# A change to a kernel

A Trainium2 kernel in raw Bass. Each change is traced through the code before it is run; then its result is given, and at the end why.

## The inputs

From the reference program:

~~~python
D_MODEL = 1024
BATCH = 1
SEQ = 256
DEPTH = 2
EPS = 1e-6
HEAD_DIM = 64
ROPE_THETA = 10000.0
BLOCK = 128
SWA_HEADS = 8
SWA_KV_HEADS = 2
SWA_WINDOW = BLOCK
DSA_HEADS = 8
DSA_KV_HEADS = 2
IDX_HEADS = 4
IDX_DIM = 64
DSA_TOPK = 256
RET_HEADS = 4
RET_KEY_DIM = 64
RET_VAL_DIM = 128
RET_CHUNK = 128
POOL_WINDOWS = (2, 4, 8, 16)
POOL_GROUP_DIM = 128
N_BRANCH = 4
BRANCH_WIDTH = 512
MEM_LEN = 256
X_HEADS = 4
X_HEAD_DIM = D_MODEL // X_HEADS
D_FF = (7 * D_MODEL) // 2
N_EXPERTS = 8
TOP_K = 2
IN_SIZES = (
    SWA_HEADS * HEAD_DIM, SWA_KV_HEADS * HEAD_DIM, SWA_KV_HEADS * HEAD_DIM,
    DSA_HEADS * HEAD_DIM, DSA_KV_HEADS * HEAD_DIM, DSA_KV_HEADS * HEAD_DIM,
    IDX_HEADS * IDX_DIM, IDX_DIM, IDX_HEADS,
    RET_HEADS * RET_KEY_DIM, RET_HEADS * RET_KEY_DIM, RET_HEADS * RET_VAL_DIM, RET_HEADS * RET_VAL_DIM,
    len(POOL_WINDOWS) * POOL_GROUP_DIM,
    N_BRANCH * D_MODEL,
)
D_IN = sum(IN_SIZES)
kernel_name = "hybrid_gated_parallel_mixer_block"
def setup_inputs(seed: int = 0) -> dict:
    key = jax.random.key(seed)
    ks = jax.random.split(key, 24)
    f32 = jnp.float32
    n_dense = (DEPTH + 1) // 2
    n_moe = DEPTH // 2
    n_pool = len(POOL_WINDOWS)
    xw = X_HEADS * X_HEAD_DIM
    def dense(k, shape, fan_in):
        return jax.random.normal(k, shape, f32) * (fan_in ** -0.5)
    def gain(k, shape, scale=0.02):
        return 1.0 + scale * jax.random.normal(k, shape, f32)
    return {
        "x": jax.random.normal(ks[0], (BATCH, SEQ, D_MODEL), f32),
        "mem": jax.random.normal(ks[1], (BATCH, MEM_LEN, D_MODEL), f32),
        "positions": jnp.arange(SEQ, dtype=jnp.int32)[None, :]
        + jax.random.randint(ks[2], (BATCH, 1), 0, 1024, dtype=jnp.int32),
        "norm_mix": gain(ks[3], (DEPTH, D_MODEL)),
        "w_in": dense(ks[4], (DEPTH, D_MODEL, D_IN), D_MODEL),
        "attn_sink": 0.5 * jax.random.normal(ks[5], (DEPTH, SWA_HEADS), f32),
        "w_branch": dense(ks[6], (DEPTH, N_BRANCH, BRANCH_WIDTH, D_MODEL), BRANCH_WIDTH),
        "w_out": dense(ks[7], (DEPTH, D_MODEL, D_MODEL), D_MODEL),
        "pool_w": dense(ks[8], (DEPTH, n_pool, POOL_GROUP_DIM, POOL_GROUP_DIM), POOL_GROUP_DIM),
        "pool_scale": gain(ks[9], (DEPTH, n_pool * POOL_GROUP_DIM), 0.1),
        "norm_cross": gain(ks[10], (DEPTH, D_MODEL)),
        "norm_mem": gain(ks[11], (DEPTH, D_MODEL)),
        "w_xq": dense(ks[12], (DEPTH, D_MODEL, xw), D_MODEL),
        "w_xkv": dense(ks[13], (DEPTH, D_MODEL, 2 * xw), D_MODEL),
        "w_xo": dense(ks[14], (DEPTH, xw, D_MODEL), xw),
        "norm_ffn": gain(ks[15], (DEPTH, D_MODEL)),
        "dense_w_gu": dense(ks[16], (n_dense, D_MODEL, 2 * D_FF), D_MODEL),
        "dense_w_down": dense(ks[17], (n_dense, D_FF, D_MODEL), D_FF),
        "router_w": dense(ks[18], (n_moe, D_MODEL, N_EXPERTS), D_MODEL),
        "moe_w_gu": dense(ks[19], (n_moe, N_EXPERTS, D_MODEL, 2 * D_FF), D_MODEL),
        "moe_w_down": dense(ks[20], (n_moe, N_EXPERTS, D_FF, D_MODEL), D_FF),
        "norm_final": gain(ks[21], (D_MODEL,)),
    }
def setup_inputs(seed=0):
    import zlib
    import numpy as np
    out = dict(_drawn_inputs(seed))
    spreads = {}
    factors = {'attn_sink': 4.372, 'norm_cross': 2.667, 'norm_final': 2.747}
    for name, (base, spread) in spreads.items():
        noise = np.random.default_rng([zlib.crc32(name.encode()), seed]).standard_normal(out[name].shape)
        drawn = base * np.exp(spread * noise) if base else spread * noise
        out[name] = __import__('jax').numpy.asarray(drawn.astype(out[name].dtype))
    for name, factor in factors.items():
        out[name] = (out[name] * factor).astype(out[name].dtype)
    return out
~~~

## The kernel

This version passes the check below. Parts that the changes do not touch are left out, as marked.

~~~python
import math
from contextlib import ExitStack
import numpy as np
import concourse.bass as bass
from concourse import mybir
F32 = mybir.dt.float32
F32R = mybir.dt.float32r
I32 = mybir.dt.int32
U32 = mybir.dt.uint32
ALU = mybir.AluOpType
ACT = mybir.ActivationFunctionType
AX = mybir.AxisListType
P = 128
EPS = 1e-6
ROPE_THETA = 10000.0
HEAD_DIM = 64
# ... lines 17 to 30 left out
SLOTS = 6
CYCLE = 6
LEAD = 5
# ... lines 34 to 36 left out
UNIT = 512
XUNITS = 4
XW = [1024, 1024, 1024, 512]
# ... lines 40 to 44 left out
def plan_chunks():
# ... lines 46 to 48 left out
        for half in range(2):
# ... lines 50 to 55 left out
    order = []
    for c in chunks:
        if c.name in ("pu", "xo0"):
            pair = by_name["idx" if c.name == "pu" else "xo1"]
            order += [(c, 0), (pair, 0), (c, 1), (pair, 1)]
        elif c.name not in ("idx", "xo1"):
            order += [(c, i) for i in range(c.blocks)]
    for n, (c, i) in enumerate(order):
# ... lines 64 to 73 stand in the diff
    def at(self, turn, step):
        return turn * len(self.steps) + (self.steps.index(step) + 1)
GROUPS = ["a0", "a1", "b0", "b1"]
def plan_job():
    order = [(w, 0, i) for w in "gu" for i in range(pieces(0))]
# ... lines 79 to 100 left out
def build(nc, x_in, mem_in, positions, norm_mix, w_in, attn_sink, w_branch, w_out, pool_w, pool_scale,
          norm_cross, norm_mem, w_xq, w_xkv, w_xo, norm_ffn, dense_w_gu, dense_w_down, router_w,
          moe_w_gu, moe_w_down, norm_final, out):
    DEPTH, D = norm_mix.shape
    T = x_in.shape[1]
# ... lines 106 to 119 stand in the diff
    assert len(DENSE) == FFN_BLOCKS and sum(XW) == F and 2 * max(XW) <= 4 * UNIT
    assert len(JOB) % CYCLE == 0 and len(JOB) % EXPERT_LO == 0
    assert MIX_BLOCKS % CYCLE == 0 and FFN_BLOCKS % CYCLE == 0 and CYCLE == SLOTS
    SMALL = [small_uses(layer) for layer in range(DEPTH)]
    small_bank = [{name: i % 4 for i, name in enumerate(uses)} for uses in SMALL]
    ctx = ExitStack()
    with ctx:
# ... lines 127 to 132 left out
        def sem(name):
            return ctx.enter_context(nc.semaphore(name))
# ... lines 135 to 137 left out
        stat0 = sb("stat0", [P, 2, 8, T], F32R)
        stat1 = sb("stat1", [P, 2, 8, T], F32R)
        raw, low_in_place = sb_shared("raw", [P, SLOTS, 4, UNIT], "low_in_place", [P, SLOTS, 4, UNIT])
        w_hi = sb("w_hi", [P, SLOTS, 4, UNIT], F32R)
# ... lines 142 to 148 left out
        area_a, area_b = area[:, 0:2048], area[:, 2048:4096]
        expert_lo4 = area_low[:, 1024:3072]
        gate, gate_low = sb_shared("gate", [P, NT, 512], "gate_low", [P, NT * 512])
# ... lines 152 to 154 left out
        ident = sb("ident", [P, P])
# ... lines 156 to 175 left out
        rs_ffn = sb("rs_ffn", [P, NT])
# ... lines 177 to 190 left out
        def view(area, lo, *shape):
            n = int(np.prod(shape))
            names = "abcd"[:len(shape)]
            pat = f"p ({' '.join(names)}) -> p {' '.join(names)}"
            return area[:, lo:lo + n].rearrange(pat, **dict(zip(names, shape)))
# ... lines 196 to 208 left out
        kT_hi, qT_hi = view(expert_lo3, 0, 8, T), view(expert_lo3, 8 * T, 8, T)
        kT_lo, qT_lo = view(tok_low, 0, 8, T), view(expert_lo1, 0, 8, T)
        v_hi = view(expert_lo2, 0, NT, D)
        v_lo = [view(gate_low, 0, NT, 512), view(expert_lo3, 8 * T, NT, 512)]
# ... lines 213 to 220 stand in the diff
        choice_pick = view(flat_heads, 3072, 2 * NT, P)
        last_pick_t = view(expert_lo3, 3584, NT, P)
        y_first_hi = expert_lo3[:, 2048:2560]
# ... lines 224 to 257 left out
        bank = [ctx.enter_context(nc.psum_tensor(f"bank{i}", [P, 512], F32)) for i in range(8)]
        def acc(c, t):
            return bank[2 * c.parity + t]
# ... lines 261 to 274 left out
        raw_landed = [sem(f"raw_landed{i}") for i in range(SLOTS)]
# ... lines 276 to 278 left out
        lo_done = sem("lo_done")
        block_used = sem("block_used")
# ... lines 281 to 292 left out
        norm_dve = Signal(sem("norm_dve"), [f"{n} {s}" for n in norm_names for s in ("sq", "inv")])
# ... lines 294 to 319 left out
        soft_dve = {g: Signal(sem(f"soft_dve_{g}"), ["max", "sunk", "shift", "sink shift", "total", "inv"]
# ... lines 321 to 323 left out
        soft_act = {g: Signal(sem(f"soft_act_{g}"), ["exp"] + (["sink exp"] if g[0] == "a" else [])) for g in GROUPS}
        ret_act = Signal(sem("ret_act"), ["squares", "root"])
# ... lines 326 to 337 stand in the diff
        ffn_hi = Signal(sem("ffn_hi"), ["hi"])
        ffn_lo = Signal(sem("ffn_lo"), ["lo"])
# ... lines 340 to 347 left out
        gate_ready = Signal(sem("gate_ready"), ["gate"])
# ... lines 349 to 356 left out
        gather_full = Signal(sem("gather_full"), ["low", "high"])
        gather_hi = Signal(sem("gather_hi"), ["low", "high"])
        gather_lo = Signal(sem("gather_lo"), ["low", "high"])
# ... lines 360 to 374 left out
        def number(b):
            return b[0] * CYCLE + b[1]
        def slot(b):
            return b[1] % SLOTS
        def landed_at(b):
            return (b[0] + (b[1] // SLOTS + 1)) * 16
        def expert_width(b):
            return 4 * UNIT
        def expert_raw(b):
            return raw[:, slot(b), :, :].rearrange("p a n -> p (a n)")[:, 0:expert_width(b)]
        def expert_hi(b):
# ... lines 386 to 401 stand in the diff
        def job_base(j):
            return j * JOB_6 + EXPERTS_BASE
        def chunk_source(name, i, layer):
            rows = slice(i * 512, (i + 1) * 512)
# ... lines 406 to 418 left out
            if name.startswith("up"):
                branch, half = "ABCD".index(name[2]), int(name[3])
                return w_branch[layer, branch, :, half * 512:(half + 1) * 512].rearrange("(k p) n -> p k n", p=P)
            if name in TURNED:
                lo = int(name[-1]) * 256
# ... lines 424 to 436 stand in the diff
                row = v * XW[0] + i * 2 * P
                return moe_w_down[0, bass.ds(e, 1), row:row + 2 * P, :].rearrange("a (k p) n -> p (a k) n", p=P)
            col = v * XW[0] + "gu".index(which) * F
            rows = D // pieces(v)
# ... lines 441 to 455 left out
        def used_at(b):
            return number(b) + (1 + SLOTS)
        def chunk_at(layer, name):
            return used_at(chunk_block(layer, CH[name], CH[name].blocks - 1))
        def gain_at(layer, kind, k):
# ... lines 461 to 467 stand in the diff
            return i == pieces(v) - 1
        def sel_of(t):
# ... lines 470 to 478 left out
        def f32_of(ap):
            return ap.bitcast(F32)
        @block.sync
        def _(sp):
            def start(dst, src, landed=inputs_landed):
                sp.dma_start(dst, src).then_inc(landed, 16)
            def load_block(b, src, width=UNIT):
                sp.wait_ge(block_used, number(b) + 1)
                sp.dma_start(raw[:, slot(b), :, 0:width], src).then_inc(raw_landed[slot(b)], 16)
            def load_expert(e, o, base, after_use=False):
                b = (base, o)
                if after_use:
                    sp.wait_ge(block_used, number(b) + 1)
                else:
                    sp.wait_ge(lo_done, number(b) + 1)
                sp.dma_start(expert_raw(b).rearrange("p (k n) -> p k n", n=XW[JOB[o][1]] if JOB[o][0] != "d" else D),
                             expert_source(e, o)).then_inc(raw_landed[slot(b)], 16)
# ... lines 496 to 506 stand in the diff
                    sp.wait_ge(block_used, number((0, n)) + 1)
                    sp.dma_start(raw[0:64, n % SLOTS, :, :], rows[0]).then_inc(raw_landed[n % SLOTS], 16)
                    sp.dma_start(raw[64:128, n % SLOTS, :, :], rows[1]).then_inc(up_landed[half], 16)
                elif c.name == "kv":
                    load_block((0, n), chunk_source("kv", i, layer), 256)
                    sp.dma_start(raw[:, n % SLOTS, :, 256:512], chunk_source("kv second", i, layer)).then_inc(kv_landed[i], 16)
                elif c.name in TURNED:
                    sp.wait_ge(block_used, number((0, n)) + 1)
                    sp.dma_start(turned_view(raw, (0, n)), chunk_source(c.name, i, layer)).then_inc(raw_landed[n % SLOTS], 16)
# ... lines 516 to 672 left out
                gp.wait_ge(gather_full.sem, gather_full.at(j - 1, "high"))
# ... lines 674 to 690 left out
        def _(act):
# ... lines 692 to 699 left out
            def hi_planned(n):
                if n >= len(PLANNED):
                    expert_hi_of((EXPERTS_BASE, n - len(PLANNED)))
                    return
                layer, c, i = PLANNED[n]
                if layer == "dense":
                    hi((0, n))
                    return
                if c.name == "kv":
                    act.wait_ge(kv_landed[i], (layer + 1) * 16)
                if c.name[:3] in ("upA", "upB"):
                    act.wait_ge(up_landed[int(c.name[3])], (2 * layer + "AB".index(c.name[2]) + 1) * 16)
                hi((0, n), c.n)
# ... lines 713 to 850 left out
            def work(layer, name, i):
# ... lines 852 to 969 left out
                elif at == ("xo1", 1):
# ... lines 971 to 973 left out
                    else:
# ... lines 975 to 979 left out
                        act.activation(part_logits[:, :], bank[0][:, 0:T], ACT.Copy).then_inc(groups_copied, 1)
                        root_of_mean(norm_act, norm_dve, layer, "ffn sq")
            def router_rows(name, q):
                act.wait_ge(small_full.sem, full_at(1, name))
                for i, k in enumerate((2 * q, 2 * q + 1)):
# ... lines 985 to 1017 stand in the diff
                if which == "g" and last_piece(v, i):
                    act.wait_ge(block_used, used_at((job_base(j), o)))
                    if v or not first:
                        act.wait_ge(ffn_hid.sem, ffn_hid.at(turn - 1, "hid"))
# ... lines 1022 to 1026 left out
                elif first and (which, v, i) == ("d", 1, 1):
                    act.wait_ge(tables_full, 1)
                    act.activation(last_pick_t, bank[4][:, P:P + T].rearrange("p (t n) -> p t n", t=NT), ACT.Copy).then_inc(last_pick_turned, 1)
# ... lines 1030 to 1035 left out
                elif (which, v, i) == ("d", XUNITS - 1, 1):
# ... lines 1037 to 1039 left out
                    act.wait_ge(gate_ready.sem, gate_ready.at(j, "gate"))
                    if not first:
                        act.wait_ge(y_stored, j * 16)
                    act.activation(y_first_hi if last else y_sb[:, 0:512], bank[6][:, :], ACT.Copy,
                                   scale=gate_now[:, 0:1]).then_inc(y_first_copied.sem, 1)
# ... lines 1045 to 1047 left out
                act.wait_ge(ffn_tr.sem, ffn_tr.at(turn, "tr"))
# ... lines 1049 to 1101 left out
            for layer in range(DEPTH):
                for c, i in ORDER:
# ... lines 1104 to 1106 left out
                    if layer == 0:
                        first_layer_extras(c.name, i)
                    if c.name not in TURNED and (layer, c.name, i) != (DEPTH - 1, "xo1", 1):
# ... lines 1110 to 1117 stand in the diff
            hi_planned(len(PLANNED) - 1 + LEAD)
            for q in range(4):
                first_gathered(q)
# ... lines 1121 to 1131 left out
            act.activation(rt[:, 0:1], ss[:, 0:1], ACT.Sqrt, bias=eps_sb[:, 0:1], scale=1.0 / D).then_inc(ends_act.sem, 1)
# ... lines 1133 to 1136 left out
            act.activation(rt[:, 1:2], ss[:, 1:2], ACT.Sqrt, bias=rrs[:, 0, 0:1], scale=1.0 / D).then_inc(ends_act.sem, 1)
            act.wait_ge(ends_dve.sem, ends_dve.at(0, "inv1"))
            for half in range(2):
                cols = slice(half * 512, (half + 1) * 512)
# ... lines 1141 to 1144 left out
        def _(dve):
            def lo(b, width=UNIT):
# ... lines 1147 to 1149 left out
            def lo_planned(n):
                if n >= len(PLANNED):
                    return
                layer, c, i = PLANNED[n]
                lo((0, n), UNIT if layer == "dense" else c.n)
# ... lines 1155 to 1348 left out
                dve.wait_ge(sig.sem, sig.at(layer, "inv"))
# ... lines 1350 to 1370 left out
                dve.wait_ge(ret_dve.sem, ret_dve.at(layer, "inv"))
# ... lines 1372 to 1440 left out
            def turned_low(layer, name):
                n = int(name[-1])
                high, low = (kT_hi, kT_lo) if name[1] == "k" else (qT_hi, qT_lo)
                dve.wait_ge(turned_hi.sem, turned_hi.at(layer, name))
                dve.tensor_tensor(low[:, 2 * n:2 * n + 2, :], turned_sums[:, n % 2, :, :], f32_of(high[:, 2 * n:2 * n + 2, :]),
                                  ALU.subtract).then_inc(turned_lo.sem, 1)
# ... lines 1447 to 1457 left out
            def work_of(layer, name, i):
                at = (name, i)
                if at == ("pu", 0):
# ... lines 1461 to 1467 stand in the diff
                elif at == ("bq", 0):
                    if layer == 0:
# ... lines 1470 to 1606 left out
            def router_rows(name, q):
                dve.wait_ge(small_full.sem, full_at(1, name))
                for i, k in enumerate((2 * q, 2 * q + 1)):
# ... lines 1610 to 1650 stand in the diff
                if which == "u" and last_piece(v, i):
                    dve.wait_ge(ffn_silu.sem, ffn_silu.at(turn, "silu"))
                    dve.wait_ge(block_used, used_at((job_base(j), o)))
                    if v or not first:
                        dve.wait_ge(ffn_tr.sem, ffn_tr.at(turn - 1, "tr"))
# ... lines 1656 to 1661 left out
                elif (which, v, i) == ("d", 1 if first else 0, 3):
# ... lines 1663 to 1666 left out
                    dve.tensor_copy(gate_now[:, :], slot_gate[:, bass.ds(j, 1)]).then_inc(gate_ready.sem, 1)
# ... lines 1668 to 1677 left out
            def expert_turned(turn, v):
                dve.wait_ge(ffn_hi.sem, ffn_hi.at(turn, "hi"))
                for h in range(XW[v] // 512):
                    tiles = slice(4 * h, 4 * h + 4)
# ... lines 1682 to 1838 left out
            for kt in range(4):
# ... lines 1840 to 1843 left out
                ins.then_inc(lo_done if kt == 3 else first_lo, 1)
# ... lines 1845 to 1855 left out
            for layer in range(DEPTH):
                for c, i in ORDER:
# ... lines 1858 to 1860 left out
                    work_of(layer, c.name, i)
                    if c.name not in TURNED:
                        lo_planned(layer * LAYER_BLOCKS + c.numbers[i] + LEAD)
# ... lines 1864 to 1872 stand in the diff
                first_gathered(q)
            expert_job(0, True)
# ... lines 1875 to 1884 left out
            dve.tensor_scalar(rrs[:, 0, 0:1], rss[:, 0, 0:1], 1.0 / D, EPS, ALU.mult, ALU.add).then_inc(ends_dve.sem, 1)
# ... lines 1886 to 1891 left out
            for half in range(2):
                cols = slice(half * 512, (half + 1) * 512)
# ... lines 1894 to 1899 left out
        def _(pe):
            def product(dst, stationary, k, cols, b, low, kt, n, start, stop):
                x_hi, x_lo = stationary[:, 0, k, cols], stationary[:, 1, k, cols]
                wh, wl = w_hi[:, slot(b), kt, 0:n], low[:, kt, 0:n]
# ... lines 1904 to 1906 left out
            def consume(b, stationary, k0, dsts, n, first, last, low=in_place_lo, between=None, signal_rows=False):
                opening = number(b) == 0
                if not opening:
                    pe.wait_ge(lo_done, number(b) + (1 + SLOTS))
                for t, dst in enumerate(dsts):
                    if t and between is not None:
                        between()
                    for kt in range(4):
                        if opening and t == 0:
                            opening_piece(kt)
                        ins = product(dst[:, 0:n], stationary, k0 + kt, slice(t * P, (t + 1) * P), b, low(b), kt, n,
                                      first and kt == 0, last and kt == 3)
                    if t == 0 and signal_rows:
                        ins.then_inc(first_rows, 1)
                ins.then_inc(block_used, 1)
# ... lines 1922 to 1934 left out
            def emptied(layer, name):
                pe.wait_ge(bank_sem(layer, name), emptied_at(layer, name))
# ... lines 1937 to 2044 left out
            def cross_scores(layer, i):
                for t in range(NT):
                    b = opened(layer, f"xs{t}{i}")
                    for j in range(2):
                        for d in range(2):
                            k, rows, dst = 2 * (2 * i + j) + d, slice(t * P, (t + 1) * P), b[:, j * T:(j + 1) * T]
# ... lines 2051 to 2059 left out
            def cross_outs(layer, i):
# ... lines 2061 to 2063 left out
                for h in (2 * i, 2 * i + 1):
                    b = opened(layer, f"xt{h}")
                    for d in range(2):
                        for k in range(2):
                            dst = b[:, d * T:(d + 1) * T].rearrange("p (t n) -> p t n", t=NT)
                            high = v_hi[:, k, h * T + d * P:h * T + (d + 1) * P]
# ... lines 2070 to 2074 left out
                    ins.then_inc(small_full.sem, 1)
            def feed_rows(layer, half):
                released(layer, f"xo{half}")
# ... lines 2078 to 2084 stand in the diff
                at = (name, i)
                if at == ("pu", 0) and layer == 0:
                    pe.wait_ge(x_landed[2], 16)
# ... lines 2088 to 2093 left out
            def after(layer, name, i):
# ... lines 2095 to 2097 left out
                elif at == ("idx", 0) and layer == 0:
                    pe.wait_ge(more_landed, 4 * 16)
                    b = opened(0, "gains")
                    pe.transpose(b[:, 0:56], more_rows, ident[0:56, 0:56]).then_inc(small_full.sem, 1)
# ... lines 2102 to 2214 left out
            def stationary_of(name):
                if name.startswith("up"):
                    return stat1, (0 if name[2] in "DA" else 4)
# ... lines 2218 to 2223 stand in the diff
                for k0 in (0, 4):
                    if k0 and c.name == "xk0":
# ... lines 2226 to 2240 stand in the diff
                at = CHUNKS.index(c)
                if at >= 2 and i == 0:
                    released(layer, CHUNKS[at - 2].name)
                stationary, k0 = stationary_of(c.name)
                if c.name in TURNED:
                    turned_products(layer, c, chunk_block(layer, c, i), stationary)
                    after(layer, c.name, i)
                    return
                consume(chunk_block(layer, c, i), stationary, k0 + 4 * i, [acc(c, t) for t in range(NT)], c.n,
# ... lines 2250 to 2290 stand in the diff
                    x_hi, x_lo = stationary[:, 0, k0 + k, cols], stationary[:, 1, k0 + k, cols]
                    for h, dst in enumerate(dsts):
                        at = slice((k * len(dsts) + h) * 512, (k * len(dsts) + h) * 512 + 512)
# ... lines 2294 to 2297 left out
                ins.then_inc(block_used, 1)
            def last_products(b, dsts, stationary, k0, cols, ktiles):
                wh, wl = expert_hi(b), expert_low(b)
                for h, dst in enumerate(dsts):
                    for k in range(ktiles):
                        x_hi, x_lo = stationary[:, 0, k0 + k, cols], stationary[:, 1, k0 + k, cols]
# ... lines 2304 to 2307 left out
                    ins.then_inc(block_used if h else y_first_full.sem, 1)
# ... lines 2309 to 2313 left out
                        pe.wait_ge(ffn_silu.sem, ffn_silu.at(turn - 1, "silu"))
# ... lines 2315 to 2323 left out
                    pe.wait_ge(gather_lo.sem, gather_lo.at(j, "high"))
                elif (which, v, i) == ("g", 0, 2):
                    pe.wait_ge(gather_lo.sem, gather_lo.at(j, "high"))
                elif which == "u" and i == 0 and (v or not first):
                    pe.wait_ge(ffn_hid.sem, ffn_hid.at(turn - 1, "hid"))
                elif which == "d" and i == 0:
                    pe.wait_ge(ffn_lo.sem, ffn_lo.at(turn, "lo"))
# ... lines 2331 to 2339 left out
                    two, ktiles = 2 * "gu".index(which), KD // pieces(v)
# ... lines 2341 to 2357 left out
                    pe.wait_ge(ffn_lo.sem, ffn_lo.at(turn + 1, "lo"))
# ... lines 2359 to 2363 left out
                pe.wait_ge(ffn_hid.sem, ffn_hid.at(turn, "hid"))
# ... lines 2365 to 2454 left out
~~~

## The check

Each version is built for the chip and then run in the instruction-level simulator with its race detector on. The run must end, and the outputs must be finite and agree with the reference within bounds. A version can fail by a data race, a semaphore race, a deadlock, NaN or inf, wrong values, a read of memory that it has not written, or a refusal by the build. The simulator fills memory that was never written with NaN and refuses most reads of bytes that still belong to an earlier tile.

## Change 1, to the kernel above

~~~diff
--- before.py
+++ after.py
@@ -64,10 +64,10 @@
         c.numbers[i] = n
     return chunks, order
 def plan_dense(units):
-    order = [("g", 0, 0), ("u", 0, 0), ("g", 0, 1), ("u", 0, 1)]
+    order = [("g", 0), ("u", 0)]
     for u in range(1, units):
-        order += [(w, u, i) for w in "gu" for i in range(2)] + [("d", u - 1, i) for i in range(2)]
-    return order + [("d", units - 1, i) for i in range(2)]
+        order += [("g", u), ("u", u), ("d", u - 1)]
+    return order + [("d", units - 1)]
 class Signal:
     def __init__(self, sem, steps):
         self.sem, self.steps = sem, list(steps)
@@ -106,14 +106,14 @@
     NT = T // P
     KD = D // P
     E, F = moe_w_down.shape[1], moe_w_down.shape[2]
-    UNITS = F // UNIT
+    UNITS = F // 256
     JOBS_MAX = E + 3
-    assert NT == 2 and KD == 8 and UNITS == 7 and E == 8 and DEPTH == 2
+    assert NT == 2 and KD == 8 and UNITS == 14 and E == 8 and DEPTH == 2
     CHUNKS, ORDER = plan_chunks()
     CH = {c.name: c for c in CHUNKS}
     DENSE = plan_dense(UNITS)
     JOB = plan_job()
-    UNIT_BLOCKS = 6
+    UNIT_BLOCKS = 3
     MIX_BLOCKS = len(ORDER)
     FFN_BLOCKS = UNITS * UNIT_BLOCKS
     LAYER_BLOCKS = MIX_BLOCKS + FFN_BLOCKS
@@ -213,8 +213,10 @@
         x_probs_hi = view(area_low, 2048, NT, 8, P)
         x_probs_lo = [view(expert_lo3, 4 * i * T, NT, 4, P) for i in range(2)]
         merged = tok
-        hid = view(area_a, 0, NT, 512)
-        silu_g = view(area_b, 0, NT, 512)
+        sum_g, sum_u = view(area_a, 0, 2, T), view(area_a, 512, 2, T)
+        silu_g, hid = view(area_b, 0, 2, T), view(area_b, 512, 2, T)
+        flat_gate = gate[:, :, :].rearrange("p t n -> p (t n)")
+        spread, all_ones, scale_row = view(flat_gate, 0, NT, P), view(flat_gate, 256, P), view(flat_gate, 512, T)
         flat_heads = heads_t[:, :, :].rearrange("p a t -> p (a t)")
         y_sb = view(flat_heads, 2048, D)
         pick = view(flat_heads, 3072, NT, P)
@@ -326,12 +328,17 @@
         ret_dve = Signal(sem("ret_dve"), ["inv"])
         up_added = Signal(sem("up_added"), [f"{b}{h}" for b in "CAB" for h in range(2)])
         xsoft_dve = Signal(sem("xsoft_dve"), [f"{s}{i}" for i in range(2) for s in ("max", "shift0", "shift", "inv", "normed")])
-        dense_tr = Signal(sem("dense_tr"), ["tr"])
+        dense_sum = Signal(sem("dense_sum"), ["g", "u"])
+        dense_scaled = Signal(sem("dense_scaled"), ["g"])
         dense_silu = Signal(sem("dense_silu"), ["silu"])
         dense_hid = Signal(sem("dense_hid"), ["hid"])
         dense_hi = Signal(sem("dense_hi"), ["hi"])
         dense_lo = Signal(sem("dense_lo"), ["lo"])
         dense_acc = Signal(sem("dense_acc"), ["half0", "half1"])
+        dense_half = sem("dense_half")
+        scales_spread = sem("scales_spread")
+        scales_full = sem("scales_full")
+        scales_copied = sem("scales_copied")
         ffn_tr = Signal(sem("ffn_tr"), ["tr"])
         ffn_silu = Signal(sem("ffn_silu"), ["silu"])
         ffn_hid = Signal(sem("ffn_hid"), ["hid"])
@@ -386,16 +393,16 @@
             return w_hi[:, slot(b), :, :].rearrange("p a n -> p (a n)")[:, 0:expert_width(b)]
         def expert_low(b):
             return expert_lo_bufs[b[1] % EXPERT_LO][:, 0:expert_width(b)]
-        def turned_view(buffer, b):
-            return buffer[:, slot(b), :, :].rearrange("p a n -> p (a n)").rearrange("p (k n) -> p k n", n=256)
+        def turned_view(buffer, b, n=256):
+            return buffer[:, slot(b), :, :].rearrange("p a n -> p (a n)").rearrange("p (k n) -> p k n", n=n)
         def in_place_lo(b):
             return low_in_place[:, slot(b), :, :]
         def plus(b, k):
             return (b[0], b[1] + k)
         def chunk_block(layer, c, i):
             return (0, layer * LAYER_BLOCKS + c.numbers[i])
-        def dense_block(which, u, i):
-            return (0, MIX_BLOCKS + DENSE.index((which, u, i)))
+        def dense_block(which, u):
+            return (0, MIX_BLOCKS + DENSE.index((which, u)))
         PLANNED = ([(0, c, i) for c, i in ORDER] + [("dense", step, None) for step in DENSE]
                    + [(1, c, i) for c, i in ORDER])
         EXPERTS_BASE = LAYER_6 + MIX_6
@@ -424,13 +431,11 @@
                 return {"k": w_xkv, "q": w_xq}[name[1]][layer, :, lo:lo + 256].rearrange("(k p) n -> p k n", p=P)
             lo = int(name[-1]) * 512
             return w1({"out": w_out, "xkv": w_xkv, "xo": w_xo}[name[:-1]], lo, 512)
-        def gu_source(w, e, unit, which, i):
-            col = unit * UNIT + which * F
-            return w[bass.ds(e, 1), i * 512:(i + 1) * 512, bass.ds(col, UNIT)].rearrange(
-                "a (k p) n -> p (a k) n", p=P)
-        def down_source(w, e, unit, half):
-            return w[bass.ds(e, 1), bass.ds(unit * UNIT, UNIT), half * 512:(half + 1) * 512].rearrange(
-                "a (k p) n -> p (a k) n", p=P)
+        def dense_source(which, u):
+            if which == "d":
+                return dense_w_down[0, u * 256:(u + 1) * 256, :].rearrange("(k p) n -> p k n", p=P)
+            col = u * 256 + "gu".index(which) * F
+            return dense_w_gu[0, :, col:col + 256].rearrange("(k p) n -> p k n", p=P)
         def expert_source(e, o):
             which, v, i = JOB[o]
             if which == "d":
@@ -461,7 +466,7 @@
             col = ("mix", "cross", "mem", "ffn").index(kind) * 16 + layer * 8 + k
             return gains[:, col:col + 1]
         def hidden_t(part, u):
-            return stat1[:, part, 4 * (u % 2):4 * (u % 2) + 4, :]
+            return stat1[:, part, 2 * (u % 4):2 * (u % 4) + 2, :]
         def expert_hid_t(part, v):
             return stat1[:, part, 0:2 * pieces(v), (v % 2) * P:(v % 2) * P + P]
         def last_piece(v, i):
@@ -496,11 +501,10 @@
             def load_planned(n):
                 layer, c, i = PLANNED[n]
                 if layer == "dense":
-                    which, u, j = c
-                    if which == "d":
-                        load_block((0, n), down_source(dense_w_down, 0, u, j))
-                    else:
-                        load_block((0, n), gu_source(dense_w_gu, 0, u, "gu".index(which), j))
+                    which, u = c
+                    sp.wait_ge(block_used, number((0, n)) + 1)
+                    sp.dma_start(turned_view(raw, (0, n), D if which == "d" else 256), dense_source(which, u)
+                                 ).then_inc(raw_landed[n % SLOTS], 16)
                 elif c.name[:3] in ("upA", "upB"):
                     branch, half = "ABCD".index(c.name[2]), int(c.name[3])
                     rows = w_branch[layer, branch, :, half * 512:(half + 1) * 512].rearrange("(g m d) n -> g d m n", g=2, d=64)
@@ -985,33 +989,28 @@
                     ins = act.activation(feed_t[:, k, :], small(1, name)[:, i * T:(i + 1) * T], ACT.Copy,
                                          scale=gain_at(1, "ffn", k))
                 ins.then_inc(bank_sem(1, name), 1)
-            def dense_work(which, u, i):
-                if (which, u, i) == ("u", 0, 0):
+            def dense_work(which, u):
+                if (which, u) == ("g", 0):
                     split_gain(0, "f2", stat0, "ffn", 2)
                     split_gain(0, "f3", stat0, "ffn", 3)
                     norm_scale(0, "ffn", tok)
-                if which == "g" and i == 1:
+                elif which == "g":
+                    dense_silu_of(u)
+                elif which == "u":
                     if u == 0:
-                        act.wait_ge(norm_dve.sem, norm_dve.at(0, "ffn inv"))
-                    else:
-                        act.wait_ge(dense_hid.sem, dense_hid.at(u - 1, "hid"))
-                    act.wait_ge(block_used, used_at(dense_block("g", u, 1)))
-                    for t in range(NT):
-                        ins = act.activation(silu_g[:, t, :], bank[t][:, :], ACT.Silu, scale=rs_ffn[:, t:t + 1])
-                    ins.then_inc(dense_silu.sem, 1)
-                    if u:
-                        hidden_turned(u - 1, 4)
-                if (which, u, i) == ("d", UNITS - 2, 1):
-                    hidden_turned(UNITS - 1, 0)
-                if (which, u, i) == ("d", UNITS - 1, 1):
+                        dense_silu_of(0)
+                    act.wait_ge(dense_hid.sem, dense_hid.at(u, "hid"))
+                    if u >= 4:
+                        act.wait_ge(block_used, used_at(dense_block("d", u - 4)))
+                    act.activation(hidden_t(0, u), hid, ACT.Copy).then_inc(dense_hi.sem, 1)
+                elif u == UNITS - 1:
                     split_gain(1, "h0", stat0, "mix", 0)
                     split_gain(1, "h1", stat0, "mix", 1)
-            def hidden_turned(u, first):
-                act.wait_ge(dense_tr.sem, dense_tr.at(u, "tr"))
-                for t in range(NT):
-                    src = bank[first + t][:, :].rearrange("p (k n) -> p k n", k=4)
-                    ins = act.activation(hidden_t(0, u)[:, :, t * P:(t + 1) * P], src, ACT.Copy)
-                ins.then_inc(dense_hi.sem, 1)
+            def dense_silu_of(u):
+                act.wait_ge(dense_scaled.sem, dense_scaled.at(u, "g"))
+                if u:
+                    act.wait_ge(dense_hid.sem, dense_hid.at(u - 1, "hid"))
+                act.activation(silu_g, sum_g, ACT.Silu).then_inc(dense_silu.sem, 1)
             def expert_work(j, o, first, last):
                 which, v, i = JOB[o]
                 turn = j * XUNITS + v
@@ -1110,8 +1109,11 @@
                         hi_planned(layer * LAYER_BLOCKS + c.numbers[i] + LEAD)
                 if layer == 0:
                     for n, step in enumerate(DENSE):
+                        if step[1]:
+                            hi_planned(MIX_BLOCKS + n + LEAD)
                         dense_work(*step)
-                        hi_planned(MIX_BLOCKS + n + LEAD)
+                        if not step[1]:
+                            hi_planned(MIX_BLOCKS + n + LEAD)
             act.wait_ge(norm_dve.sem, norm_dve.at(1, "ffn inv"))
             act.activation(tok[:, 0, :], x[:, 0, :], ACT.Copy, scale=rs_ffn[:, 0:1])
             act.activation(tok[:, 1, :], x[:, 1, :], ACT.Copy, scale=rs_ffn[:, 1:2]).then_inc(tokens_act, 1)
@@ -1461,7 +1463,7 @@
                     if layer:
                         split_gain(layer, "h2", stat0, "mix", 2)
                         split_gain(layer, "h3", stat0, "mix", 3)
-                        dve.wait_ge(dense_acc.sem, dense_acc.at(UNITS - 1, "half1"))
+                        dve.wait_ge(dense_acc.sem, dense_acc.at(0, "half1"))
                         scale_of_rows(x, k_tok, rs_mix, norm_dve, norm_act, layer, "mix ")
                 elif at == ("idx", 1):
                     rotate(layer, "idx")
@@ -1610,41 +1612,72 @@
                     ins = dve.tensor_scalar(feed_t[:, k, :], small(1, name)[:, i * T:(i + 1) * T],
                                             gain_at(1, "ffn", k), None, ALU.mult)
                 ins.then_inc(bank_sem(1, name), 1)
-            def hidden_split(u, first):
+            def dense_sums(which, u):
+                dve.wait_ge(block_used, used_at(dense_block(which, u)))
+                if u and which == "g":
+                    dve.wait_ge(dense_silu.sem, dense_silu.at(u - 1, "silu"))
+                for j in range(2):
+                    ins = dve.tensor_reduce((sum_g if which == "g" else sum_u)[:, j, :],
+                                            bank[2 * "gu".index(which) + j][:, :].rearrange("p (a n) -> p n a", a=2), AX.X, ALU.add)
+                ins.then_inc(dense_sum.sem, 1)
+            def dense_scale(u):
+                dve.wait_ge(dense_sum.sem, dense_sum.at(u, "g"))
+                dve.tensor_tensor(sum_g, sum_g, scale_row.rearrange("p (a n) -> p a n", a=1).broadcast_to([P, 2, T]), ALU.mult
+                                  ).then_inc(dense_scaled.sem, 1)
+            def dense_hidden(u):
+                dve.wait_ge(dense_sum.sem, dense_sum.at(u, "u"))
+                dve.wait_ge(dense_silu.sem, dense_silu.at(u, "silu"))
+                dve.tensor_tensor(hid, silu_g, sum_u, ALU.mult).then_inc(dense_hid.sem, 1)
+            def dense_low(u):
                 dve.wait_ge(dense_hi.sem, dense_hi.at(u, "hi"))
-                for t in range(NT):
-                    cols = slice(t * P, (t + 1) * P)
-                    src = bank[first + t][:, :].rearrange("p (k n) -> p k n", k=4)
-                    ins = dve.tensor_tensor(hidden_t(1, u)[:, :, cols], src, f32_of(hidden_t(0, u)[:, :, cols]), ALU.subtract)
-                ins.then_inc(dense_lo.sem, 1)
-            def dense_work(which, u, i):
-                if (which, u, i) == ("u", 0, 0):
+                dve.tensor_tensor(hidden_t(1, u), hid, f32_of(hidden_t(0, u)), ALU.subtract).then_inc(dense_lo.sem, 1)
+            def dense_residual(half):
+                for t in range(NT):
+                    xs = x[:, t, half * 512:(half + 1) * 512]
+                    ins = dve.scalar_tensor_tensor(out=xs, in0=bank[4 + 2 * half + t][:, :], scalar=rs_ffn[:, t:t + 1], in1=xs,
+                                                   op0=ALU.mult, op1=ALU.add)
+                ins.then_inc(dense_acc.sem, 1)
+            def dense_work(which, u, n):
+                if (which, u) == ("g", 0):
                     split_gain(0, "f2", stat0, "ffn", 2)
                     split_gain(0, "f3", stat0, "ffn", 3)
                     dve.wait_ge(acc_free[CH["xo1"].parity].sem, acc_free[CH["xo1"].parity].at(0, "xo1"))
                     scale_of_rows(x, tok, rs_ffn, norm_dve, norm_act, 0, "ffn ")
-                if which == "g" and i == 1 and u:
-                    hidden_split(u - 1, 4)
-                if which == "u" and i == 1:
-                    dve.wait_ge(dense_silu.sem, dense_silu.at(u, "silu"))
-                    dve.wait_ge(block_used, used_at(dense_block("u", u, 1)))
-                    if u:
-                        dve.wait_ge(dense_tr.sem, dense_tr.at(u - 1, "tr"))
+                    dve.memset(all_ones, 1.0)
                     for t in range(NT):
-                        ins = dve.scalar_tensor_tensor(out=hid[:, t, :], in0=bank[2 + t][:, :], scalar=rs_ffn[:, t:t + 1],
-                                                       in1=silu_g[:, t, :], op0=ALU.mult, op1=ALU.mult)
-                    ins.then_inc(dense_hid.sem, 1)
-                if which == "d":
-                    if (u, i) == (UNITS - 2, 1):
-                        hidden_split(UNITS - 1, 0)
-                    if (u, i) == (UNITS - 1, 1):
+                        ins = dve.tensor_scalar(spread[:, t, :], ident[:, :], rs_ffn[:, t:t + 1], None, ALU.mult)
+                    ins.then_inc(scales_spread, 1)
+                    lo_planned(n)
+                    dense_sums("g", 0)
+                elif (which, u) == ("u", 0):
+                    dense_sums("u", 0)
+                    dve.wait_ge(scales_full, 1)
+                    dve.tensor_copy(scale_row, bank[4][:, 0:T]).then_inc(scales_copied, 1)
+                    dve.wait_ge(scales_copied, 1)
+                    dense_scale(0)
+                    lo_planned(n)
+                    dense_hidden(0)
+                elif which == "g":
+                    dense_sums("g", u)
+                    dense_scale(u)
+                    lo_planned(n)
+                elif which == "u":
+                    dense_sums("u", u)
+                    dense_hidden(u)
+                    if u == UNITS - 1:
+                        dense_low(u)
+                    lo_planned(n)
+                else:
+                    if u + 1 < UNITS - 1:
+                        dense_low(u + 1)
+                    elif u == UNITS - 1:
+                        dve.wait_ge(dense_half, 1)
+                        dense_residual(0)
                         split_gain(1, "h0", stat0, "mix", 0)
                         split_gain(1, "h1", stat0, "mix", 1)
-                    dve.wait_ge(block_used, used_at(dense_block("d", u, i)))
-                    for t in range(NT):
-                        xs = x[:, t, i * 512:(i + 1) * 512]
-                        ins = dve.tensor_tensor(xs, xs, bank[4 + 2 * i + t][:, :], ALU.add)
-                    ins.then_inc(dense_acc.sem, 1)
+                        dve.wait_ge(block_used, used_at(dense_block("d", u)))
+                        dense_residual(1)
+                    lo_planned(n)
             def expert_work(j, o, first, last):
                 which, v, i = JOB[o]
                 turn = j * XUNITS + v
@@ -1864,9 +1897,10 @@
                     if (layer, c.name, i) != (DEPTH - 1, "xo1", 1):
                         first_expert_lows(layer * LAYER_BLOCKS + c.numbers[i])
                 if layer == 0:
-                    for n, step_ in enumerate(DENSE):
-                        dense_work(*step_)
-                        lo_planned(MIX_BLOCKS + n + LEAD)
+                    for n, (which, u) in enumerate(DENSE):
+                        dense_work(which, u, MIX_BLOCKS + n + LEAD)
+                        if (which, u) == ("u", 1):
+                            dense_low(0)
             route()
             first_expert_lows(len(PLANNED) - 1)
             for q in range(4):
@@ -2078,7 +2112,7 @@
                 rows_t(layer, f"f{2 * half}", x, 2 * half)
                 rows_t(layer, f"f{2 * half + 1}", x, 2 * half + 1)
             def mix_rows(half):
-                pe.wait_ge(dense_acc.sem, dense_acc.at(UNITS - 1, f"half{half}"))
+                pe.wait_ge(dense_acc.sem, dense_acc.at(0, f"half{half}"))
                 rows_t(1, f"h{2 * half}", x, 2 * half)
                 rows_t(1, f"h{2 * half + 1}", x, 2 * half + 1)
             def within(layer, name, i):
@@ -2218,6 +2252,17 @@
                 if name[:2] in ("xk", "xo"):
                     return stat1, 0
                 return stat0, 0
+            def turned_half(dsts, wh, wl, moving, k0):
+                for j, dst in enumerate(dsts):
+                    cols = slice(j * P, (j + 1) * P)
+                    whole, high = dst[:, :].rearrange("p (a n) -> p a n", a=2), dst[:, 0:T]
+                    steps = [(part, k) for part in ((0, 1) if k0 == 0 else (1, 0)) for k in range(k0, k0 + 4)]
+                    for part, k in steps:
+                        if part:
+                            ins = pe.matmul(high, wl[:, k, cols], moving[:, 0, k, :], start=False, stop=False)
+                        else:
+                            ins = pe.matmul(whole, wh[:, k, cols], moving[:, 0:2, k, :], start=(k == 0), stop=(k == KD - 1))
+                return ins
             def turned_products(layer, c, b, moving):
                 pe.wait_ge(lo_done, number(b) + (1 + SLOTS))
                 wh, wl = turned_view(w_hi, b), turned_view(low_in_place, b)
@@ -2226,15 +2271,7 @@
                         pe.wait_ge(mem_split.sem, mem_split.at(layer, "6"))
                     elif k0 and c.name == "xq0":
                         emptied(layer, "c3")
-                    for j in range(2):
-                        cols = slice(j * P, (j + 1) * P)
-                        whole, high = acc(c, j)[:, :].rearrange("p (a n) -> p a n", a=2), acc(c, j)[:, 0:T]
-                        steps = [(part, k) for part in ((0, 1) if k0 == 0 else (1, 0)) for k in range(k0, k0 + 4)]
-                        for part, k in steps:
-                            if part:
-                                ins = pe.matmul(high, wl[:, k, cols], moving[:, 0, k, :], start=False, stop=False)
-                            else:
-                                ins = pe.matmul(whole, wh[:, k, cols], moving[:, 0:2, k, :], start=(k == 0), stop=(k == KD - 1))
+                    ins = turned_half([acc(c, j) for j in range(2)], wh, wl, moving, k0)
                 ins.then_inc(block_used, 1)
             def mix_block(layer, c, i):
                 ready(layer, c.name, i)
@@ -2250,41 +2287,71 @@
                         i == 0, i == c.blocks - 1, between=lambda: within(layer, c.name, i),
                         signal_rows=(layer, c.name, i) == (DEPTH - 1, "xo1", 1))
                 after(layer, c.name, i)
-            def turn_hidden(u, first):
-                pe.wait_ge(dense_hid.sem, dense_hid.at(u, "hid"))
-                for t in range(NT):
-                    for k in range(4):
-                        ins = pe.transpose(bank[first + t][:, k * P:(k + 1) * P], hid[:, t, k * P:(k + 1) * P], ident[:, :])
-                ins.then_inc(dense_tr.sem, 1)
-            def dense_within(which, u, i):
-                if (which, u, i) == ("d", UNITS - 2, 1):
-                    turn_hidden(UNITS - 1, 0)
-                elif (which, u, i) == ("d", UNITS - 1, 1):
-                    mix_rows(0)
-            def dense_unit_block(which, u, i):
-                b = dense_block(which, u, i)
-                if which == "d":
-                    if i == 0:
+            def dense_turned(which, u, k0):
+                b, two = dense_block(which, u), 2 * "gu".index(which)
+                wh, wl = turned_view(w_hi, b), turned_view(low_in_place, b)
+                return turned_half([bank[two], bank[two + 1]], wh, wl, stat0, k0)
+            def dense_down(u, h, tiles):
+                b = dense_block("d", u)
+                wh, wl = turned_view(w_hi, b, D), turned_view(low_in_place, b, D)
+                cols = slice(h * 512, (h + 1) * 512)
+                for t in tiles:
+                    rows, dst = slice(t * P, (t + 1) * P), bank[4 + 2 * h + t][:, :]
+                    for k in range(2):
+                        x_hi, x_lo = hidden_t(0, u)[:, k, rows], hidden_t(1, u)[:, k, rows]
+                        first, last = u == 0 and k == 0, u == UNITS - 1 and k == 1
+                        pe.matmul(dst, x_hi, wh[:, k, cols], start=first, stop=False)
+                        pe.matmul(dst, x_hi, wl[:, k, cols], start=False, stop=False)
+                        ins = pe.matmul(dst, x_lo, wh[:, k, cols], start=False, stop=last)
+                return ins
+            def dense_ready(which, u):
+                pe.wait_ge(lo_done, number(dense_block(which, u)) + (1 + SLOTS))
+            def dense_first_units():
+                emptied(0, "f1")
+                dense_ready("g", 0)
+                dense_turned("g", 0, 0)
+                feed_rows(0, 1)
+                dense_ready("u", 0)
+                dense_turned("u", 0, 0)
+                emptied(0, "f3")
+                dense_turned("g", 0, 4).then_inc(block_used, 1)
+                dense_turned("u", 0, 4).then_inc(block_used, 1)
+                pe.wait_ge(scales_spread, 1)
+                for t in range(NT):
+                    ins = pe.matmul(bank[4][:, t * P:(t + 1) * P], all_ones, spread[:, t, :], start=True, stop=True)
+                ins.then_inc(scales_full, 1)
+            def dense_last_units():
+                a, z, both = UNITS - 2, UNITS - 1, range(NT)
+                pe.wait_ge(dense_lo.sem, dense_lo.at(a, "lo"))
+                dense_ready("d", a)
+                dense_down(a, 0, both)
+                dense_down(a, 1, [0])
+                pe.wait_ge(dense_lo.sem, dense_lo.at(z, "lo"))
+                dense_ready("d", z)
+                dense_down(z, 0, both).then_inc(dense_half, 1)
+                dense_down(a, 1, [1]).then_inc(block_used, 1)
+                dense_down(z, 1, [0])
+                mix_rows(0)
+                dense_down(z, 1, [1]).then_inc(block_used, 1)
+            def dense_unit_block(which, u):
+                if u == 0 and which != "d":
+                    if which == "g":
+                        dense_first_units()
+                elif which == "d":
+                    if u == UNITS - 2:
+                        dense_last_units()
+                    elif u < UNITS - 2:
+                        if u == 0:
+                            pe.wait_ge(scales_copied, 1)
                         pe.wait_ge(dense_lo.sem, dense_lo.at(u, "lo"))
-                    if u:
-                        pe.wait_ge(dense_acc.sem, dense_acc.at(u - 1, f"half{i}"))
-                    consume(b, stat1, 4 * (u % 2), [bank[4 + 2 * i + t] for t in range(NT)], UNIT, True, True,
-                            between=lambda: dense_within(which, u, i))
-                    return
-                if u and i == 0:
-                    if which == "g":
-                        pe.wait_ge(dense_silu.sem, dense_silu.at(u - 1, "silu"))
-                    else:
-                        pe.wait_ge(dense_hid.sem, dense_hid.at(u - 1, "hid"))
-                if u == 0 and which == "g":
-                    emptied(0, "f3" if i else "f1")
-                consume(b, stat0, 4 * i, [bank[2 * "gu".index(which) + t] for t in range(NT)], UNIT, i == 0, i == 1)
-                if which == "g" and i == 1 and u:
-                    if u >= 2:
-                        pe.wait_ge(dense_acc.sem, dense_acc.at(u - 2, "half0"))
-                    turn_hidden(u - 1, 4)
-                if (which, u, i) == ("g", 0, 0):
-                    feed_rows(0, 1)
+                        dense_ready("d", u)
+                        dense_down(u, 0, range(NT))
+                        dense_down(u, 1, range(NT)).then_inc(block_used, 1)
+                else:
+                    pe.wait_ge(dense_sum.sem, dense_sum.at(u - 1, which))
+                    dense_ready(which, u)
+                    dense_turned(which, u, 0)
+                    dense_turned(which, u, 4).then_inc(block_used, 1)
             def expert_products(b, dsts, stationary, k0, cols, ktiles, first, last):
                 wh, wl = expert_hi(b), expert_low(b)
                 for k in range(ktiles):
~~~

### Trace

**Step 1. Inventory of hunks.**
- `plan_dense`: steps become (which, u), units of 256 columns.
- Constants: `UNITS` 14, `UNIT_BLOCKS` 3.
- Views: `sum_g`, `sum_u` in area_a; `silu_g`, `hid` in area_b; `spread`, `all_ones`, `scale_row` in gate.
- Semaphores: `dense_tr` goes; `dense_sum`, `dense_scaled`, `dense_half`, `scales_*` come.
- `turned_view` gains n; `dense_source` and `load_planned` change the DMAs.
- `hidden_t`: four slots of two k-tiles in stat1.
- ACT `dense_work`: Silu from SBUF, high part of `hid`, a new order against `hi_planned`.
- DVE: `dense_sums`, `dense_scale`, `dense_hidden`, `dense_low`, `dense_residual`; the loop calls `dense_low(0)` after ("u", 1).
- `dense_acc` turns from UNITS-1 to 0.
- PE: `turned_half`, `dense_turned`, `dense_down`, first and last units.

**Step 2. Block counts.** DENSE is g0,u0, then g,u,d(u-1) for u = 1..13, then d13: 2 + 39 + 1 = 42. `FFN_BLOCKS` is 14·3 = 42, divisible by 6. PE increments `block_used` for g0, u0 in `dense_first_units`, once per later block, and for d12, d13 in `dense_last_units`; the d13 call does nothing. That is 42 increments in DENSE order, so `used_at` = number + 7 still names the right block.

**Step 3. Shapes of the loads.** A g/u block has 8·256 = 2048 elements per partition, a d block 2·1024 = 2048. Both fill `raw[:, slot]` exactly. The highest g/u column is 13·256 + 3584 + 256 = 7168 = 2F. These sources are in bounds.

**Step 4. PSUM accumulation.** `turned_half` opens each bank with a 512-column matmul at k = 0, and the later start flags are false. Low-weight products go to the first 256 columns only, and `dense_sums` adds the halves (high-x and low-x). In `dense_first_units`, g0 and u0 are both half done at once, but in banks 0,1 and 2,3. Down products hold banks 4–7 over all units with start only at u = 0, k = 0. In the tail, d13's products on bank 6 come after d12's on bank 6, and the bank 7 parts follow in the same order. Residual 0 reads banks 4,5 after `dense_half`, when both units have written them. Bank 4 is borrowed for `scale_row`, and d0 waits `scales_copied`. This holds.

**Step 5. Scale matrix.** `all_ones.T @ spread` gives column n the value rs_ffn[n] in every partition, as intended. The bytes are written before `scales_spread`. One question stays: `spread` reads `rs_ffn` on DVE, and the removed ACT wait on `norm_dve.at(0, "ffn inv")` used to order only ACT's reads of it. Whether `scale_of_rows` itself waits for its last write is in lines left out, so this is not decided here.

**Step 6. PE against DVE on the g/u banks.** For u ≥ 1 PE waits `dense_sum.at(u - 1, which)`. The increments come g0,u0,g1,u1,..., with the values 2(u-1)+1 and 2(u-1)+2, so the reduces have read the bank before PE reopens it. `dense_sums("g", u)` waits `dense_silu(u-1)` before replacing `sum_g`. ACT waits `dense_hid(u-1)` before replacing `silu_g`. Closed.

**Step 7. The single `hid` buffer, first trips.** There is one `hid` for all units, so each unit's high and low must be taken before the next write. DVE order:
- ("u",0): `dense_hidden(0)` writes hid(0), dense_hid = 1.
- ACT ("u",0): reads hid into hidden_t(0,0), dense_hi = 1.
- ("g",1): sums, scale, `lo_planned`.
- ("u",1): `dense_sums("u", 1)`, then `dense_hidden(1)` writes hid(1) over hid(0), dense_hid = 2, then `lo_planned(n)`.
- only then the loop's `if (which, u) == ("u", 1): dense_low(0)`.

Does anything keep hid(0) for `dense_low(0)`? No. `dense_low(0)` evaluates `hid - hidden_t(0, 0)` with hid = hid(1). ACT's read for unit 0 is safe, since `dense_hidden(1)` waits `dense_silu(1)`, which ACT issues after its hi(0) copy. The low part of unit 0 becomes hid(1) − hi(0), a full-size quantity and not a rounding residue. d0 then computes about hid(1) times w_down block 0.

**Step 8. Is that read even ordered?** `dense_low(0)` waits only `dense_hi.at(0, "hi")` = 1, already met by ACT's unit 0. The write of hid by `dense_hidden(1)` is the same engine's, with only `lo_planned` between. Could `lo_planned` carry the order? Its block is MIX_BLOCKS + 3 + 5, and ACT converts that block through `hi_planned` before its `dense_work("u", 1)`, the place that waits `dense_hid(1)`. So ACT's part gives no edge from hid(1). The Trainium skill's Vector engine page says that the drain does not make a same-engine read-after-write safe and that a semaphore orders it (it adds that one intervening op also removed the measured staleness). The code itself treats such pairs as needing waits: `dense_scale` waits `dense_sum` just raised on DVE, and `dve.wait_ge(scales_copied, 1)` follows the copy. The read of hid by `dense_low(0)` has no such edge to its latest writer.

**Step 9. Middle and last trips.** d0 calls `dense_low(1)`, which waits dense_hi(1); ACT raised it after waiting dense_hid(1). Here hid still holds unit 1, and hid(2) comes two steps later. d11 calls `dense_low(12)`, d12 none, and ("u",13) calls `dense_low(13)` directly after hid(13), ordered through dense_hi. Only unit 0 is misplaced. For hidden_t slots, ACT waits d(u-4) used before reuse, and the low write follows that. Good.

**Step 10. Deadlock.** PE's d0 waits dense_lo 1, given after u1, whose products PE has already issued. ACT's `hi_planned` ahead of its work needs only loads. No cycle appears.

**Step 11. Weighing.** The certain fault is `dense_low(0)` after `dense_hidden(1)`. It reads bytes of hid written by DVE with no wait between, which a race detector that holds same-engine pairs unordered meets during the run. Should the pair count as ordered, the values of unit 0's down product are grossly wrong, which the final comparison would find. The race is met earlier, so it ranks first, with wrong values close behind.

Verdict before the run: it fails with a data race (chance of passing: 4 in 100).

### Result

The version deadlocked.

~~~text
DeadlockException: Deadlock detected!
simulate(): machine quiescent with 11 timeline(s) still parked — deadlock:
  Core 0: DVE waits for ACT, ACT waits for DVE.
  The program has branches, so an instruction said to be still to come may never run.
  Core 0: DVE is stuck at I-4255 (TensorTensor, kernel.py:1150): hi_done (Sem124) is 66 and must be >= 67. ACT I-2049 (Activation, kernel.py:699) would add 1, but comes 2 instructions after I-2046, where ACT is stuck; 221 more instructions would add to it.
  Core 0: ACT is stuck at I-2046 (Activation, kernel.py:1005): dense_hid (Sem180) is 0 and must be >= 1. DVE I-4258 (TensorTensor, kernel.py:1630) would add 1, but comes 2 instructions after I-4255, where DVE is stuck; 13 more instructions would add to it.
  Core 0: PL is stuck at I-1397 (TensorTensor, kernel.py:645): rope_mult (Sem157) is 10 and must be >= 11. DVE I-4555 (TensorScalarPtr, kernel.py:1260) would add 1, but comes 181 instructions after I-4255, where DVE is stuck; 9 more instructions would add to it.
  Core 0: PE is 
~~~

## Trying a fix

DVE is stuck at line 1150 with hi_done 66 where 67 is needed; ACT is stuck at line 1005 with dense_hid 0 where 1 is needed. In DVE's `("u", 0)` branch, `lo_planned(n)` stands before `dense_hidden(0)`. ACT runs `dense_work` before `hi_planned` when `step[1]` is 0, so the conversion DVE wants follows ACT's wait for `dense_hid`. These two orders close the cycle; the PL line is a consequence, and the PE line is cut. A repair can raise `dense_hid` before DVE asks for that conversion. Reordering DVE suffices and leaves ACT alone. Steps 7 and 8 also found `dense_low(0)` after `dense_hidden(1)`; it has to run after `("g", 1)`, while `hid` still holds unit 0. Step 10 missed the cycle.

~~~diff
--- before.py
+++ after.py
@@ -1656,6 +1656,6 @@
                     dve.wait_ge(scales_copied, 1)
                     dense_scale(0)
+                    dense_hidden(0)
                     lo_planned(n)
-                    dense_hidden(0)
                 elif which == "g":
                     dense_sums("g", u)
@@ -1900,5 +1900,5 @@
                     for n, (which, u) in enumerate(DENSE):
                         dense_work(which, u, MIX_BLOCKS + n + LEAD)
-                        if (which, u) == ("u", 1):
+                        if (which, u) == ("g", 1):
                             dense_low(0)
             route()
~~~

DVE now raises `dense_hid` from `dense_scaled` and `dense_silu` alone, so ACT passes its wait and reaches `hi_planned`. `dense_low(0)` waits for `dense_hi`, which orders it after the write of `hid`, and it precedes `dense_hidden(1)`. Later units already keep this order, and no count or space changes. What remains is a hidden fault in left-out code, such as the ordering of `rs_ffn` or an alias of the gate area. Chance of passing: 83 in 100.

The patched version passed the check.

The run confirms that the program ends with right values with both hunks in; neither was tested alone, and nothing was run on a chip. The patch cures the cycle and gives up no part of the change. Two wordings are false. "From `dense_scaled` and `dense_silu` alone": `dense_hidden` waits on `dense_sum` and `dense_silu`. "It has to run after `("g", 1)`": any place after `dense_hidden(0)` and before `dense_sums("u", 1)` keeps unit 0's `hid`.

## Why change 1 failed

The deciding rule is that work behind a parked wait is not reached: the Trainium skill's PSUM page calls the ScalarE and VectorE queues strict FIFO. Before the change, ACT's wait for `dense_hid` named unit u - 1, whose product stood in an earlier step of DVE's sequence and ahead of that step's `lo_planned`. DVE therefore needed for it only conversions that ACT had issued before it reached the wait. For unit 0, ACT's order of work before `hi_planned` is the old one; the wait for `dense_hid` of the same unit is new in it, and so is DVE's `lo_planned(n)` ahead of the product.

The second fault falls under another rule: the last read of a single buffer has to precede its next write. Before the change the low part was taken from transposed copies in PSUM, and DVE waited for `dense_tr` before it replaced `hid`. A chip would hang on the first fault too, since the waits are unsatisfiable; the Trainium skill's page on debugging hangs names that cause. No chip run shows it.

The trace in hindsight. Step 10 went wrong: "ACT's `hi_planned` ahead of its work needs only loads. No cycle appears." That order holds only under `if step[1]:`; for unit 0, `if not step[1]:` puts the call after the work. Step 7 listed DVE's ("u", 0) as `dense_hidden(0)` and dropped the `lo_planned(n)` printed before it, though it noted that call for ("g", 1). Setting the two ("u", 0) sequences side by side shows the cycle.

The late `dense_low(0)` of steps 7 and 8 is a second fault by the code, but the deadlock stopped the run before it, so neither the wrong values nor the race was seen. The patched version does not have it. Step 11 ranked it first because step 10 had closed too early.

To carry over. When a change moves waits or increments relative to other work on two engines, write both engines' sequences side by side, special units included. For each wait, check that the increment it needs does not stand behind a wait for something that the waiting engine does only later.
